# Start-up load queues, timing of the FFN hidden-row split, and a later relative-bias load

A Trainium2 kernel in Tile, reviewed for correctness before it was run.

## The reference

~~~python
import math
import jax, jax.numpy as jnp
from jax import lax
import numpy as np
D_MODEL = 1024
BATCH = 1
SEQ = 256
DEPTH = 2
MEM_LEN = 256
EPS = 1e-6
D_FF = 2816
CONV_WIDTH = 3
CONV_CH = D_MODEL // 2
SWA_HEADS = 8
SWA_KV_HEADS = 2
SWA_HEAD_DIM = 64
WINDOW = 128
MOBA_HEADS = 8
MOBA_KV_HEADS = 4
MOBA_HEAD_DIM = D_MODEL // MOBA_HEADS
MOBA_BLOCK = 256
MOBA_TOPK = 3
MOBA_Q_CHUNK = 16
REL_BUCKETS = 32
REL_MAX_DIST = 128
REL_HEADS = SWA_HEADS
XA_HEADS = 4
XA_HEAD_DIM = 128
XA_W = XA_HEADS * XA_HEAD_DIM
N_EVEN = (DEPTH + 1) // 2
N_ODD = DEPTH // 2
SWA_Q_W = SWA_HEADS * SWA_HEAD_DIM
SWA_KV_W = SWA_KV_HEADS * SWA_HEAD_DIM
EVEN_IN = 3 * CONV_CH + SWA_Q_W + 2 * SWA_KV_W
EVEN_MIX = CONV_CH + SWA_Q_W
MOBA_Q_W = MOBA_HEADS * MOBA_HEAD_DIM
MOBA_KV_W = MOBA_KV_HEADS * MOBA_HEAD_DIM
ODD_IN = MOBA_Q_W + 2 * MOBA_KV_W
kernel_name = 'hybrid_shortconv_swa_moba_macaron'
def rmsnorm(x, g):
    x32 = x.astype(jnp.float32)
    y = x32 * lax.rsqrt(jnp.mean(x32 * x32, axis=-1, keepdims=True) + EPS)
    return y.astype(x.dtype) * g
def swiglu(x, w_gate, w_up, w_down):
    return (jax.nn.silu(x @ w_gate) * (x @ w_up)) @ w_down
def rel_bucket(dist):
    n = jnp.maximum(dist, 0)
    max_exact = REL_BUCKETS // 2
    nf = jnp.maximum(n, 1).astype(jnp.float32)
    large = max_exact + (jnp.log(nf / max_exact) / math.log(REL_MAX_DIST / max_exact)
                         * (REL_BUCKETS - max_exact)).astype(jnp.int32)
    large = jnp.minimum(large, REL_BUCKETS - 1)
    return jnp.where(n < max_exact, n, large)
def short_conv_mixer(b_gate, c_gate, u, conv_w):
    v = c_gate * u
    S = v.shape[1]
    vp = jnp.pad(v, ((0, 0), (CONV_WIDTH - 1, 0), (0, 0)))
    conv = vp[:, 0:S] * conv_w[0]
    for j in range(1, CONV_WIDTH):
        conv = conv + vp[:, j:j + S] * conv_w[j]
    return b_gate * conv
def sliding_window_attention(q, k, v, sinks, table):
    B, S, H, dh = q.shape
    Hkv = k.shape[2]
    G = H // Hkv
    nb = S // WINDOW
    qb = q.reshape(B, nb, WINDOW, Hkv, G, dh)
    def with_prev(t):
        t = t.reshape(B, nb, WINDOW, Hkv, dh)
        prev = jnp.pad(t, ((0, 0), (1, 0), (0, 0), (0, 0), (0, 0)))[:, :-1]
        return jnp.concatenate([prev, t], axis=2)
    kc, vc = with_prev(k), with_prev(v)
    logits = jnp.einsum('bnqkgd,bnjkd->bnkgqj', qb, kc).astype(jnp.float32) * dh ** -0.5
    qi = jnp.arange(WINDOW)[:, None]
    kj = jnp.arange(2 * WINDOW)[None, :]
    dist = qi + WINDOW - kj
    band = (dist >= 0) & (dist < WINDOW)
    mask = band[None] & ((jnp.arange(nb)[:, None, None] > 0) | (kj >= WINDOW)[None])
    bias = jnp.moveaxis(table[rel_bucket(dist)], -1, 0).reshape(Hkv, G, WINDOW, 2 * WINDOW)
    logits = jnp.where(mask[None, :, None, None], logits + bias, -jnp.inf)
    sink = sinks.astype(jnp.float32).reshape(Hkv, G)[None, None, :, :, None, None]
    m = jnp.maximum(jnp.max(logits, axis=-1, keepdims=True), sink)
    p = jnp.exp(logits - m)
    p = p / (jnp.sum(p, axis=-1, keepdims=True) + jnp.exp(sink - m))
    out = jnp.einsum('bnkgqj,bnjkd->bnqkgd', p.astype(v.dtype), vc)
    return out.reshape(B, S, H * dh)
def moba_attention(q, k, v, table):
    B, S, H, dh = q.shape
    Hkv = k.shape[2]
    G = H // Hkv
    s_pad = -(-S // MOBA_BLOCK) * MOBA_BLOCK
    nblk = s_pad // MOBA_BLOCK
    pad = ((0, 0), (0, s_pad - S), (0, 0), (0, 0))
    kblk = jnp.pad(k, pad).reshape(B, nblk, MOBA_BLOCK, Hkv, dh).transpose(0, 3, 1, 2, 4)
    vblk = jnp.pad(v, pad).reshape(B, nblk, MOBA_BLOCK, Hkv, dh).transpose(0, 3, 1, 2, 4)
    kmean = jnp.mean(kblk.astype(jnp.float32), axis=3)
    nq = S // MOBA_Q_CHUNK
    qc = q.reshape(B, nq, MOBA_Q_CHUNK, Hkv, G, dh).transpose(1, 0, 3, 4, 2, 5)
    topk = min(MOBA_TOPK, nblk)
    n_sel = topk * MOBA_BLOCK
    scale = dh ** -0.5
    b_ix = jnp.arange(B)[:, None, None, None, None]
    k_ix = jnp.arange(Hkv)[None, :, None, None, None]
    tbl = table.T.reshape(Hkv, G, REL_BUCKETS)
    k6 = jnp.arange(Hkv)[None, :, None, None, None, None]
    g6 = jnp.arange(G)[None, None, :, None, None, None]
    blk_ids = jnp.arange(nblk)
    offs = jnp.arange(MOBA_BLOCK)
    def one_chunk(args):
        ci, qx = args
        t = ci * MOBA_Q_CHUNK + jnp.arange(MOBA_Q_CHUNK)
        own = (ci * MOBA_Q_CHUNK) // MOBA_BLOCK
        gate = jnp.einsum('bkgqd,bknd->bkgqn', qx.astype(jnp.float32), kmean)
        gate = jnp.where(blk_ids < own, gate, -jnp.inf)
        _, sel = lax.top_k(gate, topk)
        valid = sel < own
        ks = kblk[b_ix, k_ix, sel]
        vs = vblk[b_ix, k_ix, sel]
        dist_sel = t[:, None, None] - (sel[..., None] * MOBA_BLOCK + offs)
        l_sel = jnp.einsum('bkgqd,bkgqsnd->bkgqsn', qx, ks).astype(jnp.float32) * scale
        l_sel = jnp.where(valid[..., None], l_sel + tbl[k6, g6, rel_bucket(dist_sel)], -jnp.inf)
        k_own = lax.dynamic_index_in_dim(kblk, own, axis=2, keepdims=False)
        v_own = lax.dynamic_index_in_dim(vblk, own, axis=2, keepdims=False)
        dist_own = t[:, None] - (own * MOBA_BLOCK + offs)[None, :]
        l_own = jnp.einsum('bkgqd,bknd->bkgqn', qx, k_own).astype(jnp.float32) * scale
        l_own = jnp.where(dist_own >= 0, l_own + tbl[:, :, rel_bucket(dist_own)], -jnp.inf)
        logits = jnp.concatenate([l_sel.reshape(l_sel.shape[:4] + (n_sel,)), l_own], axis=-1)
        p = jax.nn.softmax(logits, axis=-1).astype(v.dtype)
        p_sel = p[..., :n_sel].reshape(l_sel.shape)
        return (jnp.einsum('bkgqsn,bkgqsnd->bkgqd', p_sel, vs)
                + jnp.einsum('bkgqn,bknd->bkgqd', p[..., n_sel:], v_own))
    out = lax.map(one_chunk, (jnp.arange(nq), qc))
    return out.transpose(1, 0, 4, 2, 3, 5).reshape(B, S, H * dh)
def even_mixer(h, w_in, conv_w, sinks, w_out, table):
    B, S, _ = h.shape
    z = h @ w_in
    c1 = CONV_CH
    c2 = 2 * CONV_CH
    c3 = 3 * CONV_CH
    c4 = c3 + SWA_Q_W
    c5 = c4 + SWA_KV_W
    b_gate, c_gate, u, q, k, v = jnp.split(z, [c1, c2, c3, c4, c5], axis=-1)
    ya = short_conv_mixer(b_gate, c_gate, u, conv_w)
    yb = sliding_window_attention(q.reshape(B, S, SWA_HEADS, SWA_HEAD_DIM),
                                  k.reshape(B, S, SWA_KV_HEADS, SWA_HEAD_DIM),
                                  v.reshape(B, S, SWA_KV_HEADS, SWA_HEAD_DIM), sinks, table)
    return jnp.concatenate([ya, yb], axis=-1) @ w_out
def odd_mixer(h, w_in, w_out, table):
    B, S, _ = h.shape
    z = h @ w_in
    q, k, v = jnp.split(z, [MOBA_Q_W, MOBA_Q_W + MOBA_KV_W], axis=-1)
    y = moba_attention(q.reshape(B, S, MOBA_HEADS, MOBA_HEAD_DIM),
                       k.reshape(B, S, MOBA_KV_HEADS, MOBA_HEAD_DIM),
                       v.reshape(B, S, MOBA_KV_HEADS, MOBA_HEAD_DIM), table)
    return y @ w_out
def memory_cross_attention(h, mem_n, w_q, w_kv, w_o):
    B, S, _ = h.shape
    M = mem_n.shape[1]
    q = (h @ w_q).reshape(B, S, XA_HEADS, XA_HEAD_DIM)
    kv = (mem_n @ w_kv).reshape(B, M, 2, XA_HEADS, XA_HEAD_DIM)
    k, v = kv[:, :, 0], kv[:, :, 1]
    logits = jnp.einsum('bshd,bmhd->bhsm', q, k).astype(jnp.float32) * XA_HEAD_DIM ** -0.5
    p = jax.nn.softmax(logits, axis=-1).astype(v.dtype)
    o = jnp.einsum('bhsm,bmhd->bshd', p, v).reshape(B, S, XA_W)
    return o @ w_o
def setup_inputs(seed: int = 0) -> dict:
    key = jax.random.key(seed)
    ks = jax.random.split(key, 32)
    f32 = jnp.float32
    def w(k, shape, fan_in):
        return jax.random.normal(k, shape, f32) * fan_in ** -0.5
    def gain(k, shape):
        return 1.0 + 0.02 * jax.random.normal(k, shape, f32)
    return {
        'x': jax.random.normal(ks[0], (BATCH, SEQ, D_MODEL), f32),
        'mem': jax.random.normal(ks[1], (BATCH, MEM_LEN, D_MODEL), f32),
        'ffn1_norm': gain(ks[2], (DEPTH, D_MODEL)),
        'ffn1_w_gate': w(ks[3], (DEPTH, D_MODEL, D_FF), D_MODEL),
        'ffn1_w_up': w(ks[4], (DEPTH, D_MODEL, D_FF), D_MODEL),
        'ffn1_w_down': w(ks[5], (DEPTH, D_FF, D_MODEL), D_FF),
        'mix_norm': gain(ks[6], (DEPTH, D_MODEL)),
        'ev_w_in': w(ks[7], (N_EVEN, D_MODEL, EVEN_IN), D_MODEL),
        'ev_conv_w': w(ks[8], (N_EVEN, CONV_WIDTH, CONV_CH), CONV_WIDTH),
        'ev_sinks': 0.5 * jax.random.normal(ks[9], (N_EVEN, SWA_HEADS), f32),
        'ev_w_out': w(ks[10], (N_EVEN, EVEN_MIX, D_MODEL), EVEN_MIX),
        'od_w_in': w(ks[11], (N_ODD, D_MODEL, ODD_IN), D_MODEL),
        'od_w_out': w(ks[12], (N_ODD, MOBA_Q_W, D_MODEL), MOBA_Q_W),
        'rel_bias': 0.2 * jax.random.normal(ks[13], (REL_BUCKETS, REL_HEADS), f32),
        'xa_norm': gain(ks[14], (DEPTH, D_MODEL)),
        'xa_w_q': w(ks[15], (DEPTH, D_MODEL, XA_W), D_MODEL),
        'xa_w_kv': w(ks[16], (DEPTH, D_MODEL, 2 * XA_W), D_MODEL),
        'xa_w_o': w(ks[17], (DEPTH, XA_W, D_MODEL), XA_W),
        'mem_norm': gain(ks[18], (D_MODEL,)),
        'ffn2_norm': gain(ks[19], (DEPTH, D_MODEL)),
        'ffn2_w_gate': w(ks[20], (DEPTH, D_MODEL, D_FF), D_MODEL),
        'ffn2_w_up': w(ks[21], (DEPTH, D_MODEL, D_FF), D_MODEL),
        'ffn2_w_down': w(ks[22], (DEPTH, D_FF, D_MODEL), D_FF),
        'final_norm': gain(ks[23], (D_MODEL,)),
    }
def reference(x, mem, ffn1_norm, ffn1_w_gate, ffn1_w_up, ffn1_w_down, mix_norm,
              ev_w_in, ev_conv_w, ev_sinks, ev_w_out, od_w_in, od_w_out, rel_bias,
              xa_norm, xa_w_q, xa_w_kv, xa_w_o, mem_norm,
              ffn2_norm, ffn2_w_gate, ffn2_w_up, ffn2_w_down, final_norm):
    mem_n = rmsnorm(mem, mem_norm)
    for l in range(DEPTH):
        x = x + 0.5 * swiglu(rmsnorm(x, ffn1_norm[l]), ffn1_w_gate[l], ffn1_w_up[l], ffn1_w_down[l])
        h = rmsnorm(x, mix_norm[l])
        if l % 2 == 0:
            i = l // 2
            x = x + even_mixer(h, ev_w_in[i], ev_conv_w[i], ev_sinks[i], ev_w_out[i], rel_bias)
        else:
            i = l // 2
            x = x + odd_mixer(h, od_w_in[i], od_w_out[i], rel_bias)
        x = x + memory_cross_attention(rmsnorm(x, xa_norm[l]), mem_n, xa_w_q[l], xa_w_kv[l], xa_w_o[l])
        x = x + 0.5 * swiglu(rmsnorm(x, ffn2_norm[l]), ffn2_w_gate[l], ffn2_w_up[l], ffn2_w_down[l])
    return rmsnorm(x, final_norm)
_drawn_inputs = setup_inputs
def setup_inputs(seed=0):
    import zlib
    import numpy as np
    out = dict(_drawn_inputs(seed))
    spreads = {}
    factors = {'ffn1_norm': 4.157,
     'ev_sinks': 5.402,
     'xa_norm': 8.0,
     'mem_norm': 8.0,
     'ffn2_norm': 6.158,
     'final_norm': 2.901}
    for name, (base, spread) in spreads.items():
        noise = np.random.default_rng([zlib.crc32(name.encode()), seed]).standard_normal(out[name].shape)
        drawn = base * np.exp(spread * noise) if base else spread * noise
        out[name] = __import__('jax').numpy.asarray(drawn.astype(out[name].dtype))
    for name, factor in factors.items():
        out[name] = (out[name] * factor).astype(out[name].dtype)
    return out
~~~

## The kernel before

This version passed the check below.

Parts that the change does not touch are left out, as marked.

~~~python
import heapq
import math
from collections import deque
from contextlib import ExitStack
from itertools import chain
import numpy as np
import concourse.bacc as bacc
import concourse.bass as bass
import concourse.tile as tile
from concourse import mybir
from concourse.bass_utils import run_bass_kernel_spmd
from concourse.masks import make_identity
F32 = mybir.dt.float32
F32R = mybir.dt.float32r
AF = mybir.ActivationFunctionType
ALU = mybir.AluOpType
AX = mybir.AxisListType
PSUM = bass.MemoryType.PSUM
DRAM = bass.MemoryType.DRAM
P = 128
D = 1024
KT = D // P
S = 256
FF = 2816
FT = FF // P
DEPTH = 2
EPS = 1e-6
NEG = -1e30
BUCKETS = 32
MAX_DIST = 128
WINDOW = 128
WARM = 9
BLK = 8
CHUNK = 16
SIDE = 4
FIRST = KT * SIDE
STEP = S + SIDE * P
NTILES = 4 * (2 * KT * FT + FT * KT) + KT * 18 + KT * KT + KT * 16 + KT * KT + 2 * (KT * 12 + 4 * KT)
NORMS = ["ffn1_norm", "mix_norm", "xa_norm", "ffn2_norm"]
VCOL = {(n, l): (i * DEPTH + l) * KT for i, n in enumerate(NORMS) for l in range(DEPTH)}
VCOL["mem_norm"] = len(NORMS) * DEPTH * KT
VCOL["conv"] = VCOL["mem_norm"] + KT
VCOL["sinks"] = VCOL["conv"] + 3 * 4
NVEC = VCOL["sinks"] + 8
class Stream:
    AHEAD_BLOCKS = 4
    AHEAD_CHUNKS = 3
    BUFS = 5
    def __init__(self, nc, pool, first, src):
        self.nc, self.pool, self.first, self.src = nc, pool, first, src
        self.order = []
        self.raw, self.split = {}, {}
        self.n_loaded = FIRST // BLK
        self.n_split = 0
        self.due = deque()
        self.n_due = 0
        self.fine = False
        self.part = None
        self.pin = None
    def _raw(self):
        return self.pool.tile([P, CHUNK * P], F32, name="raw", bufs=4)
    def load_first(self):
        rows = []
        for k in range(KT):
            if k % 2 == 0:
                t = self.raw[k // 2] = self._raw()
            o = k % 2 * STEP
            cuts = (0, S + P, STEP) if k == 0 else (0, STEP)
            for i, j in zip(cuts, cuts[1:]):
                self.nc.sync.dma_start(t[:, o + i:o + j], self.first[k][:, i:j])
            rows.append(t[:, o:o + S])
        return rows
    def chunk_of(self, b):
        if b * BLK < FIRST:
            return b, (S, STEP + S)
        c, o = divmod(b * BLK - FIRST, CHUNK)
        return FIRST // BLK + c, (o * P, (o + BLK // 2) * P)
    def _load_to(self, n):
        while self.n_loaded < min(n, FIRST // BLK + (NTILES - FIRST) // CHUNK):
            c = self.n_loaded
            t = self.raw[c] = self._raw()
            self.nc.sync.dma_start(t, self.src[c - FIRST // BLK])
            self.n_loaded += 1
    def _due_to(self, n):
        while self.n_due < min(n, NTILES // BLK):
            self.due.append(self.n_due)
            self.n_due += 1
    def begin(self):
        b = self.due.popleft()
        c, (left, right) = self.chunk_of(b)
        self._load_to(c + 1)
        hi = self.pool.tile([P, BLK * P], F32R, name="whi", bufs=self.BUFS)
        lo = self.pool.tile([P, BLK * P], F32R, name="wlo", bufs=self.BUFS)
        self.split[b] = (hi, lo)
        self.split.pop(b - self.BUFS, None)
        self.n_split = b + 1
        return hi, lo, self.raw[c], left, right
    def piece(self, block, i, j):
        hi, lo, raw, left, right = block
        o = left + i * P if i < BLK // 2 else right + (i - BLK // 2) * P
        src, at = raw[:, o:o + (j - i) * P], slice(i * P, j * P)
        for ins in (self.nc.scalar.activation(hi[:, at], src, AF.Copy),
                    self.nc.vector.tensor_tensor(lo[:, at], src, hi[:, at].bitcast(F32), op=ALU.subtract)):
            if self.pin:
                self.pin(ins)
    def step(self):
        if self.part:
            self.piece(self.part, BLK // 2, BLK)
            self.part = None
        elif self.due:
            self.part = self.begin()
            self.piece(self.part, 0, BLK // 2)
    def fill(self):
        if self.part:
            self.step()
        if not self.due:
            return
        block = self.begin()
# ... lines 119 to 124 left out
    def take(self, name, layer, row, col, n=1, rows=1, other=None):
# ... lines 126 to 138 left out
        if self.part and self.n_split == b + 1 and o + n > BLK // 2:
            self.step()
        hi, lo = self.split[b]
        return hi[:, o * P:(o + n) * P], lo[:, o * P:(o + n) * P]
class Order:
    def __init__(self):
        self.t = 0.0
        self.tasks = []
        self.n = 0
    def after(self, delay, fn, cost):
        heapq.heappush(self.tasks, (self.t + delay, self.n, fn, cost))
        self.n += 1
# ... lines 151 to 160 left out
                self.t += cost
                fn()
            elif self.tasks and self.tasks[0][0] <= ready:
                self.t = self.tasks[0][0]
                self._task()
            else:
                self.t = ready
    def _task(self):
        _, _, fn, cost = heapq.heappop(self.tasks)
        self.t += cost
        fn()
def always():
    return 0.0
def paired(t):
    return t.rearrange("p (b a) -> p a b", b=2)
def halves(t):
    return t.rearrange("p (b a) -> p b a", b=2)
def unpaired(ps):
    return ps.rearrange("p (a b) -> p b a", b=2)
class Split:
    def __init__(self, t):
        v = t.rearrange("p (b m a) -> p b m a", b=2, m=2)
        self.v, self.hi, self.lo = v, v[:, :, 0], v[:, :, 1]
        self.both = paired(t)
        self.high, self.low = self.both[:, :P], self.both[:, P:]
def build(nc, tc, ctx, a):
    consts = ctx.enter_context(tc.tile_pool(name="consts", bufs=1))
    wpool = ctx.enter_context(tc.tile_pool(name="wpool", bufs=1))
    act = ctx.enter_context(tc.tile_pool(name="act", bufs=1))
    psum = ctx.enter_context(tc.tile_pool(name="psum", bufs=1, space=PSUM))
    dram = ctx.enter_context(tc.tile_pool(name="dram", bufs=1, space=DRAM))
    def acc_tile():
        return psum.tile([P, 512], F32, name="acc", bufs=4)
    def sc_tile():
        return psum.tile([P, 512], F32, name="sc", bufs=2)
    def tr_tile():
        return psum.tile([P, 512], F32, name="tr", bufs=2)
    def w1():
        return act.tile([P, S], F32, name="w1", bufs=8)
    def w2():
        return act.tile([P, 512], F32, name="w2", bufs=6)
    def p2():
        return act.tile([P, 512], F32R, name="p2", bufs=4)
    x = consts.tile([P, KT, S], F32, name="x")
    vecs = consts.tile([P, NVEC], F32, name="vecs")
    warm = consts.tile([P, P], F32, name="warm")
    nc.vector.memset(warm, 0.0)
    ws = Stream(nc, wpool, a["w0"], a["w"])
    nc.scalar.dma_start(vecs, a["vecs"])
    first_rows = ws.load_first()
    ws._load_to(ws.n_loaded + 1)
    ident = consts.tile([P, P], F32, name="ident")
    make_identity(nc, ident)
    ones = consts.tile([P, 1], F32, name="ones")
    nc.gpsimd.memset(ones, 1.0)
    mhalf = consts.tile([P, 2], F32, name="mhalf")
    nc.gpsimd.memset(mhalf, -0.5)
    nc.scalar.activation(act.tile([P, 2], F32, name="ms", bufs=2), warm[:, :2], AF.Silu)
    zeros = nc.const_aps.tensor_like(0.0, warm)
    pt = tr_tile()
    for _ in range(WARM):
        nc.tensor.matmul(pt[:, :P], zeros, zeros, start=True, stop=True)
    pe = Order()
    def col(key, k):
        c = VCOL[key] + k
        return vecs[:, c:c + 1]
    class Normed:
        pass
    def new_normed(key, name, n_bufs, keep=False):
        n = Normed()
        n.key = key
        n.x = [None] * KT
        n.name, n.n_bufs = name, n_bufs
        n.acc = None
        n.ready = False
        n.waiting = []
        n.keep = keep
        return n
    def normed_tile(n, k, src, stream=None, on_dve=False):
        g = col(n.key, k)
        n.x[k] = x2 = Split(act.tile([P, 2 * S], F32R, name=n.name, bufs=n.n_bufs))
        if on_dve:
            nc.vector.tensor_scalar(x2.hi, halves(src), g, None, op0=ALU.mult)
        else:
            nc.scalar.activation(x2.hi, halves(src), AF.Copy, scale=g)
        nc.vector.scalar_tensor_tensor(x2.lo, halves(src), g, x2.hi.bitcast(F32), op0=ALU.mult, op1=ALU.subtract)
        if stream is not None:
            squares(n, k, stream)
    def squares(n, k, stream):
        if k < KT - 2:
            if k % 2 == 0:
                return
            sq = w2()
            nc.scalar.activation(sq, stream[:, k - 1:k + 1].rearrange("p k s -> p (k s)"), AF.Square)
            if k == 1:
                n.acc = sq
            else:
                nc.vector.tensor_tensor(n.acc, n.acc, sq, op=ALU.add)
            if k == KT - 3:
                two, n.acc = n.acc, act.tile([P, S], F32, name="sqacc", bufs=2)
                nc.vector.tensor_tensor(n.acc, two[:, :S], two[:, S:], op=ALU.add)
        else:
            sq = act.tile([P, S], F32, name="sq", bufs=1)
            nc.scalar.activation(sq, stream[:, k], AF.Square)
            nc.vector.tensor_tensor(n.acc, n.acc, sq, op=ALU.add)
    def norm_scale(n, delay=2300, unpin=False, wide=True, turn=True):
        def sums():
            pt = tr_tile()
            ms = act.tile([P, 2], F32, name="ms", bufs=2)
# ... lines 270 to 278 left out
            n.rcol = act.tile([P, 2], F32, name="rcolm" if n.keep else "rcol", bufs=1 if n.keep else 2)
            nc.gpsimd.tensor_tensor(n.rcol, ms, mhalf, op=ALU.pow)
            pe.after(*((12000 if n.keep else 2200, spread, 120) if wide else (1400, known, 0)))
        def spread():
            pt = tr_tile()
            for t in range(2):
                nc.tensor.transpose(pt[:, t * P:(t + 1) * P], n.rcol[:, t:t + 1].to_broadcast([P, P]), ident)
            n.rbc = act.tile([P, S], F32, name="rbcm" if n.keep else "rbc", bufs=1 if n.keep else 2)
            nc.scalar.activation(n.rbc, pt[:, :S], AF.Copy)
            known()
        def known():
# ... lines 290 to 295 left out
            n.waiting = []
        pe.after(delay, sums, 250)
    def when_scaled(n, fn):
        if n.ready:
# ... lines 300 to 316 left out
    def group(name, layer, c, n, evac, scaled=True):
        cell = []
        def part(ks):
            def go():
# ... lines 321 to 325 left out
                if ks[-1] == KT - 1:
# ... lines 327 to 330 left out
                    if not n.ready:
                        src = halves(w1())
                        nc.scalar.activation(src, unpaired(ps[:, :S]), AF.Copy)
                    when_scaled(n, lambda: evac(src))
            return always, go, len(ks) * 327
        return [part(range(4)), part(range(4, 8))]
    def group_tok(name, layer, c, n, evac):
        ps = []
        def part(ks):
            def go():
# ... lines 341 to 349 left out
                if ks[-1] == KT - 1:
                    when_scaled(n, lambda: evac(ps))
            return always, go, len(ks) * 1300
        return [part(range(k, k + 2)) for k in range(0, KT, 2)]
    def add_to_x(j, part, nxt):
        nc.vector.tensor_tensor(halves(x[:, j]), part, halves(x[:, j]), op=ALU.add)
        normed_tile(nxt, j, x[:, j], x)
    def split_into(x2, src):
        nc.scalar.activation(x2.hi, src, AF.Copy)
        nc.vector.tensor_tensor(x2.lo, src, x2.hi.bitcast(F32), op=ALU.subtract)
        return x2
    def h_tile():
        return Split(act.tile([P, 2 * S], F32R, name="h", bufs=FT))
    def split_tile(src):
        return split_into(h_tile(), src)
    def split_all(parts):
        for hi, _, src in parts:
            nc.scalar.activation(hi, src, AF.Copy)
        for hi, lo, src in parts:
            nc.vector.tensor_tensor(lo, src, hi.bitcast(F32), op=ALU.subtract)
    def to_tokens(out):
        tok = dram.tile([S, D], F32, name="tok")
        to = tok.rearrange("(c i) (k p j) -> p k i c j", i=32, p=4, j=32)
        for k in range(0, KT, 2):
            t = act.tile([P, 2 * S], F32, name="q2", bufs=2)
            tc.keep_in_program_order(nc.vector.transpose(t, x[:, k:k + 2].rearrange("p k s -> p (k s)")))
            for p in range(4):
                for i in range(2):
                    tc.keep_in_program_order(nc.gpsimd.dma_start(
                        to[p, k + i], t[32 * p:32 * p + 32, i * S:(i + 1) * S].rearrange("i (c j) -> i c j", j=32)))
        nc.gpsimd.dma_start(out, tok.rearrange("(u q) f -> q u f", u=2))
    def ffn(which, layer, n, nxt, first=False, last=False):
        h = [None] * FT
        gate, up = f"{which}_w_gate", f"{which}_w_up"
        def turned_back(f0, s, c):
            t = act.tile([P, 8 * c * 32], F32, name=("v", "k2")[f0 // 4 % 2], bufs=1)
            to = t.rearrange("p (b u c i) -> p u c b i", b=4, u=2, c=c)
            for u in range(2):
                nc.vector.transpose(to[:, u], s[u].rearrange("p (c b j) -> p c b j", c=c, b=4))
            d = dram.tile([P, 8 * c * 32], F32, name="turn", bufs=2)
            nc.gpsimd.dma_start(d, t)
            for b in range(4):
                nc.gpsimd.dma_start(t[32 * b:32 * b + 32].rearrange("j (a x) -> j a x", a=4),
                                   d.rearrange("(a j) (b x) -> b j a x", a=4, b=4)[b])
            back = t.rearrange("p (a u c i) -> p c u a i", a=4, u=2, c=c)
            def split():
                for i in range(c):
                    h[f0 + i] = x2 = h_tile()
                    hi, lo = (m.rearrange("p u (a i) -> p u a i", a=4) for m in (x2.hi, x2.lo))
                    tc.keep_in_program_order(nc.scalar.activation(hi, back[:, i], AF.Copy))
                    tc.keep_in_program_order(nc.vector.tensor_tensor(lo, back[:, i], hi.bitcast(F32), op=ALU.subtract))
            pe.after(22000, split, 0)
        def rows_of(name, c, bank, evac, other=None):
            ps = []
            def part(ks):
                def go():
                    if ks[0] == 0:
                        ps.extend(bank() for _ in range(2))
                    for k in ks:
                        wh, wl = (paired(w) for w in ws.take(name, layer, k * P, c, 4, other=other))
                        for u in range(2):
                            xh, xl = (n.x[k].v[:, u, m] for m in range(2))
                            nc.tensor.matmul(ps[u], xh, wh, start=k == 0, stop=False)
                            nc.tensor.matmul(ps[u], xh, wl, start=False, stop=False)
                            nc.tensor.matmul(ps[u], xl, wh, start=False, stop=k == KT - 1)
                    ws.flush()
                    if ks[-1] == KT - 1:
                        when_scaled(n, lambda: evac(ps))
                return always, go, len(ks) * 1300
            return [part(range(k, k + 2)) for k in range(0, KT, 2)]
        def hidden(f0):
            state = {}
            def r(u):
                return n.rcol[:, u:u + 1]
            def gated(ps):
                state["s"] = [w2() for _ in range(2)]
                for u in range(2):
                    nc.scalar.activation(state["s"][u], ps[u], AF.Silu, scale=r(u))
            def product(ps):
                for u, t in enumerate(state["s"]):
                    nc.vector.scalar_tensor_tensor(t, ps[u], r(u), t, op0=ALU.mult, op1=ALU.mult)
                turned_back(f0, state["s"], 4)
            def both(ps):
                ts = [w2()[:, :S] for _ in range(2)]
                for u, t in enumerate(ts):
                    g, v = ps[u].rearrange("p (a b) -> p b a", b=2)[:, 0], ps[u].rearrange("p (a b) -> p b a", b=2)[:, 1]
                    nc.scalar.activation(t, g, AF.Silu, scale=r(u))
                    nc.vector.scalar_tensor_tensor(t, v, r(u), t, op0=ALU.mult, op1=ALU.mult)
                turned_back(f0, ts, 2)
            if f0 + 4 > FT:
                return rows_of(gate, f0 * P, acc_tile, both, up)
            return (rows_of(gate, f0 * P, sc_tile if f0 // 4 % 2 else acc_tile, gated) +
                    rows_of(up, f0 * P, acc_tile, product))
        def have(ks):
            return lambda: math.inf if any(h[k] is None for k in ks) else 0.0
        def down(j, ks, cell):
            def go():
                if ks[0] == 0:
                    cell.append((sc_tile if j in (4, 5) else acc_tile)())
                ps = cell[0]
                ws.fine = j == KT - 1
                for k in ks:
                    w = ws.take(f"{which}_w_down", layer, k * P, j * P)
                    (mm_narrow if ws.fine else mm)(ps, w, h[k], k == 0, k == FT - 1)
                if ks[-1] == FT - 1:
                    for part in (ps[:, :S],) if ws.fine else (ps[:, :S], ps[:, S:]):
                        nc.vector.scalar_tensor_tensor(halves(x[:, j]), unpaired(part), 0.5, halves(x[:, j]),
# ... lines 457 to 460 left out
        def downs():
            cells = [[] for _ in range(KT)]
            cuts = (0, FT // 4 * 4 - 4, FT // 4 * 4, FT)
            return ([down(j, range(*cut), cells[j]) for cut in zip(cuts, cuts[1:]) for j in range(4)] +
                    [down(j, range(FT), cells[j]) for j in range(4, KT)])
        def down_tok():
            late = 2 * (ws.BUFS - 1)
            pss, got, mean = {}, {}, [EPS, EPS]
            def part(fs, *regions):
                c = regions[0][1] // 512
                def go():
                    for f in fs:
                        if (f, c) not in got:
                            got[f, c] = ws.take(f"{which}_w_down", layer, f * P, c * 512, 4)
                        for reg in regions:
# ... lines 476 to 482 left out
                            nc.tensor.matmul(ps, hh, wl, start=False, stop=False)
                            nc.tensor.matmul(ps, hl, wh, start=False, stop=f == FT - 1)
                    if fs[-1] == FT - 1:
                        for u, c0, c1 in regions:
                            evac_tok(u, slice(c0, c1), pss[u, c0, c1])
                return have(fs), go, sum(len(fs) * (c1 - c0) * 654 // 512 for _, c0, c1 in regions)
            def evac_tok(u, at, ps):
                y = xtok[:, u, at]
                nc.vector.scalar_tensor_tensor(y, ps, 0.5, y, op0=ALU.mult, op1=ALU.add)
                ms = act.tile([P, 1], F32, name="mean", bufs=4)
# ... lines 493 to 498 left out
                r = act.tile([P, 1], F32, name="rcol", bufs=2)
# ... lines 500 to 505 left out
                for i, j in zip(cuts[1:], cuts[2:]):
                    nc.vector.tensor_scalar(xtok[:, u, i:j], xtok[:, u, i:j], r, None, op0=ALU.mult)
                    nc.sync.dma_start(out[:, i:j], xtok[:, u, i:j])
            end = range(FT - late, FT)
            right = ((0, 512, D), (1, 512, 768), (1, 768, D))
            return [part(range(i, i + 2), (0, 0, 512), (1, 0, 512)) for i in range(0, FT, 2)] + [
                part(range(FT - late), *right)] + [part(end, reg) for reg in right]
        if first:
            for k in range(KT):
                pe.after(12000 + 1800 * (k // 2), lambda k=k: squares(n, k, x), 0)
        norm_scale(n, 18900 if first else 2300, unpin=True, turn=not first, wide=False)
        if last:
            xtok = act.tile([P, 2, D], F32, name="bias", bufs=1)
            gfin = act.tile([P, D], F32, name="kT", bufs=1)
            src = a["final_norm"]
            nc.sync.dma_start(gfin, bass.AP(tensor=src.tensor, offset=src.offset, ap=[[0, P], [1, D]]))
            when_scaled(n, lambda: pe.after(6000, lambda: to_tokens(xtok), 0))
        ups = [f for f0 in range(0, FT, 4) for f in hidden(f0)]
        pe.run(ups + (down_tok() if last else downs()))
    def small(name):
        return act.tile([P, 2], F32, name=name, bufs=4)
# ... lines 527 to 531 left out
    CAUSAL = ((0, P), (P, 3 * P))
    FULL = ((0, S), (S, 2 * S))
    def softmax(pss, bias, sink):
        pr = w2()
        neg, den = small("neg"), small("den")
        for t, (a0, a1) in enumerate(CAUSAL):
            view = halves if len(pss[t].shape) == 3 else lambda v: v
            b = bias[:, :] if t else bias[:, P:]
            nc.vector.tensor_tensor_reduce(view(pr[:, a0:a1]), pss[t], view(b), -1.0,
                                           -NEG if sink is None else sink[1], ALU.add, ALU.min, neg[:, t:t + 1])
        for t, (a0, a1) in enumerate(CAUSAL):
            nc.scalar.activation(pr[:, a0:a1], pr[:, a0:a1], AF.Exp, bias=neg[:, t:t + 1], scale=-1.0,
                                 accum_out=den[:, t:t + 1])
        if sink is not None:
            es = small("es")
            nc.scalar.activation(es, neg, AF.Exp, bias=sink[0])
            ws.fill()
            nc.vector.tensor_tensor(den, den, es, op=ALU.add)
# ... lines 550 to 553 left out
    def q2_tile():
        return Split(act.tile([P, 2 * S], F32R, name="q2", bufs=2))
    def attend_all(n, q2, k2, v2, values, done):
# ... lines 557 to 566 left out
        def soft():
# ... lines 568 to 571 left out
            for t, (a0, a1) in enumerate(FULL):
                nc.scalar.activation(halves(pr[:, a0:a1]), unpaired(ps[:, a0:a1]), AF.Exp, bias=neg[:, t:t + 1],
                                     scale=n.rs[:, t:t + 1], accum_out=den[:, t:t + 1])
            ws.step()
# ... lines 576 to 584 left out
            state["p"] = pr
            pe.after(4300, go_turn, 450)
        def go_turn():
            if len(turned) > 1:
                pe.after(500, go_turn, 0)
                return
            turned.append(True)
# ... lines 592 to 600 left out
            state["pT"] = [m.rearrange("p (b u a) -> p u a b", b=2, u=2) for m in (hi, lo)]
            pe.after(2200, go_weigh, 680)
        def go_weigh():
            if values() > pe.t:
                pe.after(min(values() - pe.t, 1300), go_weigh, 0)
                return
            turned.pop()
# ... lines 608 to 615 left out
            ws.step()
        pe.after(1000, go_scores, 680)
    turned = []
    def weigh_two(prs, v2, store, delay):
        state = {}
        def go_turn():
            if turned:
                pe.after(400, go_turn, 0)
                return
            turned.append(True)
            first, last = tr_tile(), tr_tile()
            for s, pr in enumerate(prs):
                for to, at in ((0, 0), (1, 1)):
                    nc.tensor.transpose(first[:, s * S + to * P:s * S + (to + 1) * P], pr[:, at * P:(at + 1) * P], ident)
            for s, pr in enumerate(prs):
                nc.tensor.transpose(last[:, s * P:(s + 1) * P], pr[:, 2 * P:3 * P], ident)
            hi, lo, end = p2(), p2(), p2()
            nc.scalar.activation(hi, first, AF.Copy)
            nc.vector.tensor_tensor(lo, first, hi.bitcast(F32), op=ALU.subtract)
            end = Split(end)
            nc.scalar.activation(end.hi, halves(last[:, :S]), AF.Copy)
            nc.vector.tensor_tensor(end.lo, halves(last[:, :S]), end.hi.bitcast(F32), op=ALU.subtract)
            state["pT"] = (paired(hi), paired(lo)), (end.high, end.low)
            pe.after(1600, go_weigh, 1000)
        def go_weigh():
            turned.clear()
# ... lines 642 to 649 left out
            ws.flush()
        pe.after(delay, go_turn, 700)
    def attend_causal(q, k2, bias, prs):
        def go_scores():
            q2 = split_into(q2_tile(), halves(q))
            ps = sc_tile()
            for t, (out, kh, kl) in enumerate(((ps[:, :P], k2.hi[:, 0], k2.lo[:, 0]), (ps[:, P:3 * P], k2.high, k2.low))):
# ... lines 657 to 659 left out
                nc.tensor.matmul(out, ql, kh, start=False, stop=True)
            prs.append(softmax([ps[:, :P], unpaired(ps[:, P:3 * P])], bias, None))
        pe.after(1400, go_scores, 680)
    def attend_two(q, k2, v2, biases, sinks, done):
        state = {}
# ... lines 665 to 677 left out
        def store(out):
# ... lines 679 to 681 left out
            done(x2)
        pe.after(1400, go_scores, 1000)
    def out_proj(name, layer, o, nxt, early):
        n_k = len(o)
        fillers = []
        for js, cuts in ((range(0, 4), (0, *early, n_k)), (range(4, 8), (0, n_k))):
            ps = {}
            for part, j in [(range(*cut), j) for cut in zip(cuts, cuts[1:]) for j in js]:
# ... lines 690 to 702 left out
    line = dram.tile([2, 8, 384], F32, name="line")
    dists = dram.tile([2, P, 8, 384], F32, name="dists")
    def make_bias(behind):
        t = act.tile([8, 768 + BUCKETS + 1], F32, name="kT", bufs=1)
# ... lines 707 to 721 left out
    def load_bias(which):
        t = act.tile([P, 8, 256], F32, name="bias", bufs=1)
# ... lines 724 to 742 left out
    def mem_v_group(layer, half, vh, vl):
# ... lines 744 to 749 left out
        def part(k0):
            def go():
# ... lines 752 to 763 left out
                if k0 + 4 == KT:
                    made[layer, half] = pe.t + 1300
            return always, go, 8 * 3 * 112
        return [part(0), part(4)]
    def collector(o, i):
        def done(t):
            o[i] = (t, pe.t + 900)
        return done
    def kv2_tiles():
        k = act.tile([P, 4 * S], F32R, name="kT", bufs=1)
# ... lines 774 to 776 left out
        v = act.tile([P, 2 * S], F32R, name="v", bufs=1)
        return (k[:, :2 * S], k[:, 2 * S:]), (v[:, :S], v[:, S:])
    def even_mixer(n, nxt, bias, sinks, kv2, extra):
# ... lines 780 to 788 left out
        def evac_v(t):
            vT = w1()
            nc.vector.tensor_tensor(halves(vT), t, halves(n.rbc), op=ALU.mult)
            def go():
# ... lines 793 to 796 left out
                nc.vector.tensor_tensor(v2[1], pt[:, :S], v2[0].bitcast(F32), op=ALU.subtract)
            pe.after(800, go, 150)
        def evac_q(i):
            def fn(t):
                q = w1()
                nc.vector.scalar_tensor_tensor(halves(q), t, 64 ** -0.5, halves(n.rbc), op0=ALU.mult, op1=ALU.mult)
                attend_two(q, k2, lambda t: [v[:, t * P:(t + 1) * P] for v in v2], [bias[:, i], bias[:, i + 4]],
                           [[t[:, h:h + 1] for t in sinks] for h in (i, i + 4)], collector(o, 4 + i))
            return fn
        conv = {}
        def evac_c(c):
            def fn(t):
                conv[c] = act.tile([P, S], F32, name="cg", bufs=1)
                nc.scalar.activation(halves(conv[c]), t, AF.Copy)
            return fn
        def square_scale():
            n.rsq = act.tile([P, S], F32, name="sq", bufs=1)
            nc.scalar.activation(n.rsq, n.rbc, AF.Square)
        def evac_u(c):
            def fn(t):
                u = w1()
                nc.vector.tensor_tensor(halves(u), t, halves(n.rsq), op=ALU.mult)
                cv = act.tile([P, S + 2], F32, name="cv", bufs=2)
# ... lines 820 to 837 left out
        W = "ev_w_in"
# ... lines 839 to 845 left out
        norm_scale(n)
        pe.run(f + extra + out_proj("ev_w_out", 0, o, nxt, ()))
    def odd_mixer(n, nxt, bias, extra):
        k2 = [h_tile() for _ in range(4)]
        vh, vl = (act.tile([P, 2, 512], F32R, name=name, bufs=1) for name in ("kT", "v"))
        o = [None] * 8
        prs = [[] for _ in range(4)]
        def evac_q(h):
# ... lines 854 to 859 left out
            def fn(t):
                q = w1()
                nc.vector.scalar_tensor_tensor(halves(q), t, 128 ** -0.5, halves(n.rbc), op0=ALU.mult, op1=ALU.mult)
                attend_causal(q, k2[c], bias[:, h], prs[c])
                if s == 1:
                    weigh_two(prs[c], lambda t: [v[:, t, c * P:(c + 1) * P] for v in (vh, vl)], store, 6600)
            return fn
        W = "od_w_in"
        f = k_groups(W, 0, 1024, n, k2) + v_group(W, 0, 1536, n, vh, vl)
        for h in range(8):
            f += group(W, 0, h * P, n, evac_q(h))
        norm_scale(n)
        pe.run(f + extra + out_proj("od_w_out", 0, o, nxt, (6,)))
    def memory(layer, n, nxt, k2):
        o = [None] * 4
        v2 = act.tile([P, 2, 2, 512], F32R, name="bias", bufs=1)
        def scale():
            n.rs = small("rs")
            nc.vector.tensor_scalar(n.rs, n.rcol, 128 ** -0.5, None, op0=ALU.mult)
        def evac_q(h):
            def fn(t):
                at = slice(h * P, (h + 1) * P)
                attend_all(n, split_into(q2_tile(), t), k2[h], lambda u: (v2[:, 0, u, at], v2[:, 1, u, at]),
                           lambda: made.get((layer, h // 2), math.inf), collector(o, h))
                ws.step()
            return fn
        when_scaled(n, scale)
        norm_scale(n, wide=False, turn=False)
        ws.pin = tc.keep_in_program_order
        f = [group("xa_w_q", layer, h * P, n, evac_q(h), scaled=False) for h in range(4)]
        v = [mem_v_group(layer, i, v2[:, 0], v2[:, 1]) for i in range(2)]
        pe.run(f[0] + f[1] + v[0] + f[2] + f[3] + v[1] + out_proj("xa_w_o", layer, o, nxt, (2, 3)))
    xn = lambda key: new_normed(key, "x", KT)
    n = xn(("ffn1_norm", 0))
    ws._due_to(ws.AHEAD_BLOCKS)
    for k in range(KT):
        normed_tile(n, k, first_rows[k], on_dve=k == 0)
        if k % 2 == 0:
            block = ws.begin()
        cuts = (0, 1, SIDE) if k == 0 else (0, SIDE)
        for i, j in zip(cuts, cuts[1:]):
            ws.piece(block, k % 2 * SIDE + i, k % 2 * SIDE + j)
        if k == KT // 2 - 1:
            nc.gpsimd.tensor_copy(x[:, 0, :1], block[1][:, :1].bitcast(F32))
            nc.sync.dma_start(x, a["xT"])
    ws._load_to(ws.n_loaded + 1)
    nxt = xn(("mix_norm", 0))
    early = {}
    nsinks = consts.tile([P, 8], F32, name="nsinks")
    def biases():
        nc.vector.tensor_scalar(nsinks, vecs[:, VCOL["sinks"]:VCOL["sinks"] + 8], -1.0, None, op0=ALU.mult)
        make_bias(n.rcol)
        early["bias"] = load_bias(0)
    mn = new_normed("mem_norm", "h", FT, keep=True)
    def load_mem():
        mem = wpool.tile([P, KT, S], F32, name="raw", bufs=4)
        nc.sync.dma_start(mem, a["memT"])
        return mem
    def mem_scale():
        mem = load_mem()
        for k in range(KT):
            squares(mn, k, mem)
        norm_scale(mn, 30000, turn=False)
    pe.after(30000, biases, 0)
    pe.after(60000, mem_scale, 0)
    ffn("ffn1", 0, n, nxt, first=True)
    bias, sinks = early["bias"], (vecs[:, VCOL["sinks"]:VCOL["sinks"] + 8], nsinks)
    def mem_keys(layer):
        k2 = act.tile([P, 4, 2 * S], F32R, name="k2", bufs=1)
        keys[layer] = [Split(k2[:, h]) for h in range(4)]
        pe.after(9000, lambda: [normed_tile(mn, k, m[:, k]) for m in [load_mem()] for k in range(KT)], 0)
        return k_groups("xa_w_kv", layer, 0, mn, keys[layer])
    keys = {}
    n, nxt = nxt, xn(("xa_norm", 0))
    even_mixer(n, nxt, bias, sinks, kv2_tiles(), mem_keys(0))
    n, nxt = nxt, xn(("ffn2_norm", 0))
    memory(0, n, nxt, keys[0])
    bias = load_bias(1)
    n, nxt = nxt, xn(("ffn1_norm", 1))
    ffn("ffn2", 0, n, nxt)
    n, nxt = nxt, xn(("mix_norm", 1))
    ffn("ffn1", 1, n, nxt)
    n, nxt = nxt, xn(("xa_norm", 1))
    odd_mixer(n, nxt, bias, mem_keys(1))
    n, nxt = nxt, xn(("ffn2_norm", 1))
    memory(1, n, nxt, keys[1])
    ffn("ffn2", 1, nxt, None, last=True)
    assert len(ws.order) == NTILES, (len(ws.order), NTILES)
    return ws.order
def runs():
    n = 255 - np.arange(S)
    exact = BUCKETS // 2
    nf = np.maximum(n, 1).astype(np.float32)
    large = exact + (np.log(nf / np.float32(exact)) / np.float32(math.log(MAX_DIST / exact))
                     * np.float32(BUCKETS - exact)).astype(np.int32)
    bucket = np.where(n < exact, n, np.minimum(large, BUCKETS - 1))
    cuts = [0] + [i for i in range(1, S) if bucket[i] != bucket[i - 1]] + [S]
    return [(BUCKETS - 1 - int(bucket[i]), i, j) for i, j in zip(cuts, cuts[1:])]
def tokens_last(m):
    return np.ascontiguousarray(m.reshape(S, KT, P).transpose(2, 1, 0))
def kernel(**inputs):
    inp = {k: np.asarray(v) for k, v in inputs.items()}
    nc = bacc.Bacc("TRN2", target_bir_lowering=False, num_devices=1)
    shapes = {"w0": (KT, P, STEP), "w": ((NTILES - FIRST) // CHUNK, P, CHUNK * P), "xT": (P, KT, S), "memT": (P, KT, S), "vecs": (P, NVEC), "final_norm": (1, D),
              "table": (8, BUCKETS + 1)}
    a = {k: nc.dram_tensor(f"in_{k}", s, F32, kind="ExternalInput").ap() for k, s in shapes.items()}
    a["out"] = nc.dram_tensor("out", (S, D), F32, kind="ExternalOutput").ap()
    with tile.TileContext(nc, schedule_with_timeline_sim=True) as tc, ExitStack() as ctx:
        order = build(nc, tc, ctx, a)
    heads = np.concatenate([np.r_[i * 64:i * 64 + 64, (i + 4) * 64:(i + 4) * 64 + 64] for i in range(4)])
    cols = np.r_[0:1536, 1536 + heads, 2048:2304]
    rows = np.r_[0:512, 512 + heads]
    w = {k: inp[k] for k in inp if "_w_" in k}
    w["ev_w_in"] = inp["ev_w_in"][:, :, cols]
    w["ev_w_out"] = inp["ev_w_out"][:, rows]
    xT = tokens_last(inp["x"][0])
    first = np.empty((KT, P, STEP), inp["x"].dtype)
    first[:, :, :S] = xT.transpose(1, 0, 2)
    stream = np.empty(((NTILES - FIRST) // CHUNK, P, CHUNK, P), inp["x"].dtype)
    for i, (name, layer, r, c, step) in enumerate(order):
        t = w[name][layer, r:r + P, c:c + P * step:step]
        if i < FIRST:
            o = S + i % SIDE * P
            first[i // SIDE, :, o:o + P] = t
        else:
            stream[(i - FIRST) // CHUNK, :, (i - FIRST) % CHUNK] = t
# ... lines 986 to 991 left out
    arrays = {
        "w0": first,
        "w": stream.reshape(shapes["w"]),
        "xT": xT,
# ... lines 996 to 1003 left out
~~~

## The change

The change tunes where loads and splits fall in the program. The tail of the first weight row goes out on the scalar queue, and the small vector table is loaded after the first rows, so the first tiles arrive sooner. In the FFN, the split of transposed hidden rows is placed 34000 ns after its round trip through DRAM starts, except for the last two groups, so that the engines do not stall on DMA. The first bias load moves out of the early `biases` task to a later point in the first FFN.

~~~diff
--- before.py
+++ after.py
@@ -66,9 +66,9 @@
                 t = self.raw[k // 2] = self._raw()
             o = k % 2 * STEP
             cuts = (0, S + P, STEP) if k == 0 else (0, STEP)
             for i, j in zip(cuts, cuts[1:]):
-                self.nc.sync.dma_start(t[:, o + i:o + j], self.first[k][:, i:j])
+                (self.nc.scalar if i else self.nc.sync).dma_start(t[:, o + i:o + j], self.first[k][:, i:j])
             rows.append(t[:, o:o + S])
         return rows
     def chunk_of(self, b):
         if b * BLK < FIRST:
@@ -205,10 +205,10 @@
     vecs = consts.tile([P, NVEC], F32, name="vecs")
     warm = consts.tile([P, P], F32, name="warm")
     nc.vector.memset(warm, 0.0)
     ws = Stream(nc, wpool, a["w0"], a["w"])
+    first_rows = ws.load_first()
     nc.scalar.dma_start(vecs, a["vecs"])
-    first_rows = ws.load_first()
     ws._load_to(ws.n_loaded + 1)
     ident = consts.tile([P, P], F32, name="ident")
     make_identity(nc, ident)
     ones = consts.tile([P, 1], F32, name="ones")
@@ -397,9 +397,9 @@
                     h[f0 + i] = x2 = h_tile()
                     hi, lo = (m.rearrange("p u (a i) -> p u a i", a=4) for m in (x2.hi, x2.lo))
                     tc.keep_in_program_order(nc.scalar.activation(hi, back[:, i], AF.Copy))
                     tc.keep_in_program_order(nc.vector.tensor_tensor(lo, back[:, i], hi.bitcast(F32), op=ALU.subtract))
-            pe.after(22000, split, 0)
+            pe.after(34000 if f0 < FT // 4 * 4 - 4 else 22000, split, 0)
         def rows_of(name, c, bank, evac, other=None):
             ps = []
             def part(ks):
                 def go():
@@ -908,9 +908,8 @@
     nsinks = consts.tile([P, 8], F32, name="nsinks")
     def biases():
         nc.vector.tensor_scalar(nsinks, vecs[:, VCOL["sinks"]:VCOL["sinks"] + 8], -1.0, None, op0=ALU.mult)
         make_bias(n.rcol)
-        early["bias"] = load_bias(0)
     mn = new_normed("mem_norm", "h", FT, keep=True)
     def load_mem():
         mem = wpool.tile([P, KT, S], F32, name="raw", bufs=4)
         nc.sync.dma_start(mem, a["memT"])
@@ -921,8 +920,9 @@
             squares(mn, k, mem)
         norm_scale(mn, 30000, turn=False)
     pe.after(30000, biases, 0)
     pe.after(60000, mem_scale, 0)
+    pe.after(100000, lambda: early.update(bias=load_bias(0)), 0)
     ffn("ffn1", 0, n, nxt, first=True)
     bias, sinks = early["bias"], (vecs[:, VCOL["sinks"]:VCOL["sinks"] + 8], nsinks)
     def mem_keys(layer):
         k2 = act.tile([P, 4, 2 * S], F32R, name="k2", bufs=1)
~~~

## The check

The check is the build for the chip, then a run in the instruction-level simulator with its race detector on. The run must end, and the outputs must be finite and agree with the reference within bounds. The ways it can end:

A. it passes
B. a data race: two accesses to the same memory (SBUF, PSUM or DRAM) that nothing orders, a PSUM bank conflict among them
C. a semaphore race: a wait that different increments can meet, or an increment or clear that is not ordered with a wait and can change what the wait sees
D. deadlock or hang: instructions wait on each other for ever, whether the build finds the cycle, the simulator stops, or the run times out
E. NaN or inf turns up in an output or on the way
F. wrong values: finite, but they differ from the reference by more than the check allows
G. a read of memory that was never written or still holds another tile's data, or an access out of bounds
H. the build refuses the kernel: no space, an operand or instruction that the hardware rules do not allow, or a check of the builder such as low-precision accumulation
I. the chip stops the program with an error

## The review, before the run

**Hidden-row round trip (riskiest).** `turned_back` takes its tile from `name=("v", "k2")[f0 // 4 % 2], bufs=1`. Groups 0, 8 and 16 share the `v` slot, and groups 4, 12 and 20 share the `k2` slot. VectorE transposes write the tile, GpSimd DMAs send it to `turn` and back, and `split` reads it. A tile's slot is free only after `split` has read it.

`split` is traced by `pe.after(34000 if f0 < FT // 4 * 4 - 4 else 22000, split, 0)`. With FT = 22 the bound is 16, so groups 0, 4, 8 and 12 get 34000.

Each `rows_of` costs 4 × 2600 = 10400, so a full group (gate plus up) costs 20800. The last group, f0 = 20, takes the `f0 + 4 > FT` branch and costs 10400. Counting from the start of the FFN, `turned_back` is traced near these times:

- f0 = 0 at 20800, split at 54800; `v` is next used at 62400. Safe.
- f0 = 4 at 41600, split at 75600; `k2` is next used at 83200. Safe.
- f0 = 8 at 62400, split at 96400; `v` is next used at 104000. Safe.
- f0 = 12 at 83200, split at 117200; `k2` is next used at 114400. **Out of order by 2800.**

Tasks inside that window add little: the memory-norm `sums` (250) and `spread` (120) in the first FFN, and zero for the bias load. The gap stays near 31570, below 34000. The old 22000 fitted inside 31200.

So the transposes of group 20 into the new `k2` tile are traced before the reads of group 12's tile. Their first write needs the slot, which group 12's split must release. A free scheduler could let that split go first. However, the split is wrapped as `tc.keep_in_program_order(nc.vector.tensor_tensor(lo, back[:, i], ...))`, on the same VectorE as the transposes.

The helper's body is not shown. Its other uses (`ws.pin` during `memory`, the transposes and the DMAs in `to_tokens`) only make sense if it stops an instruction from passing earlier ones on its engine. Under that meaning, transpose 20 waits for the slot, the slot waits for split 12, and split 12 waits behind transpose 20. The build would find that cycle. If the helper orders only marked instructions among themselves, the schedule resolves and the values are right.

**Consumers of `h`.** `down` is gated by `have(ks)`. `downs()` needs h[0..15] first, so no filler can move split 12 earlier; the order model jumps to 117200. `h_tile` calls still come in order 12, 16, 20. `turn`'s last readers are traced inside `turned_back`, so it adds no cycle.

**First row on two queues.** The two pieces of k = 0 write disjoint columns, `[0, S+P)` and `[S+P, STEP)`. Both are tracked accesses to one tile, so each reader waits for its own DMA. Safe.

**`vecs` later.** `normed_tile` reads `col(...)` after the load is traced. Safe.

**Bias load at 100000.** It follows `make_bias` at 30000, so `dists` is written before it is read. It fires before the last hidden group ends near 114400, so `early["bias"]` exists when `ffn` returns. The `bias` slot has no earlier holder.

**PSUM.** Banks and accumulation groups are unchanged; `both` evacuates its PSUM into `w2` before the transposes. `w2` has six buffers, and group 20 holds two.

**Numerics.** No arithmetic changes.

The least trusted place is the 34000 delay for f0 = 12 against the short last group on the single `k2` slot.

A 0.31, B 0.01, C 0.01, D 0.60, E 0.01, F 0.02, G 0.02, H 0.02, I 0.00

Forecast: D

## The result

The version deadlocked.

~~~text
DeadlockException: Deadlock detected!
Tile cv_2511 (needed by I-2512, InstMemset from kernel.py::820) is waiting for a slot of tag 'cv' (without tag= or offset=, a tile's tag is its name) of pool 'act' (bufs=2); all of that tag's slots are held by cv_2293, cv_2405.
Tile k2_1134 (needed by I-1135, InstStreamTranspose from kernel.py::388) is waiting for a slot of tag 'k2' (without tag= or offset=, a tile's tag is its name) of pool 'act' (bufs=1); all of that tag's slots are held by k2_868.
Tile raw_1387 (needed by I-1388, InstDMACopy from kernel.py::82) is waiting for a slot of tag 'raw' (without tag= or offset=, a tile's tag is its name) of pool 'wpool' (bufs=4); all of that tag's slots are held by raw_1199, raw_1254, raw_1297, raw_1345.
Tile whi_1292 (needed by I-1294, InstActivation from kernel.py::102) is waiting for a slot of tag 'whi' (without tag= or offset=, a tile's tag is its name) of pool 'wpool' (bufs=5); all of that tag's slots are held by whi_1090, whi_1124, whi_1194, whi_1237, whi_1288.
If the tiles on a line above must be live at the same time, raise bufs= for their tag or give some of them another tag.
  line 967, in kernel: with tile.TileContext(nc, schedule_with_timeline_sim=True) as tc, ExitStack() as ctx:
~~~

## The repair

A later version passed the same check. Against the failing version:

~~~diff
--- before.py
+++ after.py
@@ -392,19 +392,19 @@
                 nc.gpsimd.dma_start(t[32 * b:32 * b + 32].rearrange("j (a x) -> j a x", a=4),
                                    d.rearrange("(a j) (b x) -> b j a x", a=4, b=4)[b])
             back = t.rearrange("p (a u c i) -> p c u a i", a=4, u=2, c=c)
             def split():
                 for i in range(c):
                     h[f0 + i] = x2 = h_tile()
                     hi, lo = (m.rearrange("p u (a i) -> p u a i", a=4) for m in (x2.hi, x2.lo))
                     tc.keep_in_program_order(nc.scalar.activation(hi, back[:, i], AF.Copy))
                     tc.keep_in_program_order(nc.vector.tensor_tensor(lo, back[:, i], hi.bitcast(F32), op=ALU.subtract))
-            pe.after(34000 if f0 < FT // 4 * 4 - 4 else 22000, split, 0)
+            pe.after(28000 if f0 < FT // 4 * 4 - 4 else 22000, split, 0)
         def rows_of(name, c, bank, evac, other=None):
             ps = []
             def part(ks):
                 def go():
                     if ks[0] == 0:
                         ps.extend(bank() for _ in range(2))
                     for k in ks:
                         wh, wl = (paired(w) for w in ws.take(name, layer, k * P, c, 4, other=other))
                         for u in range(2):
~~~

## Why

**The fault.** In `turned_back` a tile is taken with `name=("v", "k2")[f0 // 4 % 2], bufs=1`. In each FFN the `k2` slot therefore serves groups 4, 12 and 20 in turn. VectorE transposes write the tile (`nc.vector.transpose(to[:, u], ...)`). Its last readers are the copies and subtractions in `split`, which are traced later by `pe.after(34000 if f0 < FT // 4 * 4 - 4 else 22000, split, 0)`. With FT = 22 the bound is 16, so group 12 gets 34000.

**The arithmetic.** A full group costs 8 × 2600 = 20800. Group 20 takes the `f0 + 4 > FT` branch and costs only 10400.
- Group 12 calls `turned_back` near 83200, so its split is traced near 117200.
- Group 16 ends near 104000 and group 20 near 114400.
- So group 20's transposes are traced about 2800 before group 12's split.

The other users of these slots keep their order. Group 4 splits at 75600, before 83200; group 0 at 54800, before 62400; group 8 at 96400, before 104000.

**The message.** `k2_1134` is wanted by I-1135, the `InstStreamTranspose` at line 388, and the slot is held by `k2_868`. Its number is below that of `cv_2511`, which is needed at line 820 in `even_mixer`, and the even mixer is traced after the first FFN. That places the pair in the first FFN. By the count above, groups 12 and 20 are the only `k2` pair out of order there.

In code order:
1. The holder's tile, group 12's, is written.
2. The waiter, group 20's transpose, follows.
3. The holder's last reads, group 12's split, come after the waiter.

The transpose waits for the slot, and the slot waits for the split. The split's subtraction runs on VectorE too and is wrapped in `tc.keep_in_program_order`, so it stays behind the transpose. That closes the cycle.

The other lines of the message fit as consequences. The first part of `downs()` reads `h[0]` to `h[15]`, which includes group 12's tiles. The matmuls that read group 12's tiles cannot run, so the `whi` tiles waiting for them are not released, and neither are the `raw` tiles behind them. `cv` lies further on, in the even mixer.

**The repair.** It changes one number, 34000 to 28000. Group 12's split is now traced near 83200 + 28000 = 111200, about 3200 before group 20's `turned_back`. The reads that free the slot again come before the write that needs it. This cures the cycle and silences no check.

The margin still rests on the planner's cost numbers. A shorter last group or a longer delay could bring the cycle back. The moved bias load, the later `vecs` load and the scalar-queue piece all remain in the passing version, so none of them causes the deadlock by itself.

**Not settled.** The body of `keep_in_program_order` is left out. The transposes in `turned_back` are not wrapped, so how a wrapped split is tied to an unwrapped transpose is inferred from the deadlock. The times are approximate, because some planner lines are left out.

## On a chip

The build itself stopped with the deadlock, so no program exists that could reach a chip. This rests on the tool's message, raised while the `TileContext` was being closed; nothing shown says how a chip would behave with such an order.

## The review in hindsight

The review forecast D and named the place that failed. The step that decided it was setting each group's split time beside the next use of the same single slot: "f0 = 12 at 83200, split at 117200; `k2` is next used at 114400. **Out of order by 2800.**" It noticed that group 20 is half as long as the others, which is why only that pair is inverted. It also checked that the old 22000 fitted.

Its one open link was whether the wrapped split could overtake the unwrapped transposes. It tied that to the unseen body of `keep_in_program_order`, and the run supports the reading it preferred. The bias load, `vecs` and queue changes it called safe are all kept in the version that passed.

## What to carry to other kernels

When a change delays the task that last reads a tile, compare the new delay with the time until the next first write that needs the same slot, for every pair of users. Work out the short last trip separately, since it leaves less room than the steady ones. With `bufs=1`, a reader traced after the next writer and held in program order on that writer's engine can close a cycle. In a slot deadlock with several lines, look first for the tile whose holder's reads come after the waiter in code order; the other lines may only be queued behind it.
